# A change to a kernel

A Trainium2 kernel in raw Bass. Each change is traced through the code before it is run; then its result is given, and at the end why.

## The inputs

From the reference program:

~~~python
D_MODEL = 1024
BATCH = 1
SEQ = 512
DEPTH = 2
CHUNK = 64
N_MIXERS = 4
RMS_EPS = 1e-6
A_HEADS = 16
A_HEAD_DIM = D_MODEL // A_HEADS
A_WIDTH = A_HEADS * A_HEAD_DIM
A_LEFT_CHUNKS = 8
A_BAND = (A_LEFT_CHUNKS + 1) * CHUNK
A_MAX_REL = 256
A_REL_SIZE = (CHUNK - 1) + A_MAX_REL + 1
SG_FF = 6 * D_MODEL
SG_HALF = SG_FF // 2
SG_GROUPS = 8
SG_WINDOW = 128
GLA_HEADS = 4
GLA_KEY_WIDTH = D_MODEL // 2
GLA_VALUE_WIDTH = D_MODEL
GLA_DK = GLA_KEY_WIDTH // GLA_HEADS
GLA_DV = GLA_VALUE_WIDTH // GLA_HEADS
GLA_GATE_RANK = 16
GLA_TAU = 16.0
GLA_IN_WIDTH = 2 * GLA_KEY_WIDTH + 2 * GLA_VALUE_WIDTH + GLA_GATE_RANK
SB_HEADS = 16
SB_HEAD_DIM = D_MODEL // SB_HEADS
SB_WIDTH = SB_HEADS * SB_HEAD_DIM
SB_BLOCK = 128
FFN_HIDDEN = 4 * D_MODEL
DEPTH_2 = 1
ATTN_WIDTH = 512
N_HEADS = 8
HEAD_DIM = 64
N_KV_GROUPS = 2
HEADS_PER_GROUP = N_HEADS // N_KV_GROUPS
KV_WIDTH = N_KV_GROUPS * HEAD_DIM
CMP_LEN = 32
CMP_STRIDE = 16
CMP_HIDDEN = 256
SEL_BLOCK = 64
SEL_TOPN = 16
def setup_inputs(seed=0):
    out = dict(first_inputs(seed))
    for name, value in second_inputs(seed + 1).items():
        if name != "x":
            out[name + "_2"] = value
    return out
def setup_inputs(seed=0):
    import zlib
    import numpy as np
    out = dict(_drawn_inputs(seed))
    spreads = {}
    factors = {'norm_mix': 3.529,
     'a_q_gain': 8.0,
     'a_k_gain': 8.0,
     'a_rel_bias': 3.118,
     'b_v_gain': 6.637,
     'b_b_s': 5.618,
     'b_ada_2': 8.0,
     'norm_g_2': 8.0,
     'q_norm_g_2': 8.0,
     'k_cmp_norm_g_2': 21.679,
     'k_slc_norm_g_2': 8.0,
     'k_win_norm_g_2': 8.0,
     'cmp_pos_k_2': 8.0,
     'cmp_pos_v_2': 8.0,
     'cmp_w1_k_2': 6.278,
     'cmp_w2_k_2': 6.613,
     'ssm_a_re_2': 64.0,
     'ssm_a_im_2': 64.0,
     'ssm_log_dt_2': 64.0,
     'ssm_b_re_2': 64.0,
     'ssm_b_im_2': 64.0,
     'ssm_c_re_2': 64.0,
     'ssm_c_im_2': 64.0,
     'glu_w_2': 3.521,
     'glu_b_2': 200.0}
    for name, (base, spread) in spreads.items():
        noise = np.random.default_rng([zlib.crc32(name.encode()), seed]).standard_normal(out[name].shape)
        drawn = base * np.exp(spread * noise) if base else spread * noise
        out[name] = __import__('jax').numpy.asarray(drawn.astype(out[name].dtype))
    for name, factor in factors.items():
        out[name] = (out[name] * factor).astype(out[name].dtype)
    return out
~~~

## The kernel

This version passes the check below. Parts that the changes do not touch are left out, as marked.

~~~python
import concourse.bass as bass
from concourse import mybir
from concourse.alu_op_type import AluOpType as ALU
from contextlib import ExitStack
import math
F32 = mybir.dt.float32
F32R = mybir.dt.float32r
ACT = mybir.ActivationFunctionType
AX = mybir.AxisListType
P = 128
T = 512
D = 1024
KT = D // P
TT = T // P
HT = T // 2
# ... lines 16 to 30 left out
S_FFN1 = S_BUO + N_BUO
S_HQ = S_FFN1 + N_FFN
S_HKV = S_HQ + 2
# ... lines 34 to 41 stand in the diff
ADA2_TILES = 24
N_ADA = 2 * ADA_TILES + ADA2_TILES
ADA_FIRST = 12
# ... lines 45 to 47 left out
A_HEADS, HD = 16, 64
SG_HALF, SG_GROUPS = 3072, 8
H_HEADS, H_GROUPS, N_BR = 8, 2, 3
CMP_N, CMP_PAD = 31, 32
G_ALL, CH, ST, L = 32, 16, 64, 8
NCH = T // L
GB = 8
# ... lines 55 to 60 left out
def program(nc, I, out, tab_d, tz_d):
    ctx = ExitStack()
    with ctx:
        sems = {}
        def sem(name):
            if name not in sems:
                sems[name] = ctx.enter_context(nc.semaphore(name))
            return sems[name]
        def sb(name, shape, dt=F32):
            return ctx.enter_context(nc.sbuf_tensor(name, shape, dt))
        ARENA = nc.sbuf_base + 31 & ~31
        placed = [0]
        def at(name, offset, shape, dt=F32):
            size = 4 * math.prod(shape[1:])
            assert ARENA + offset + size <= nc.sbuf_usable_end, (name, offset, size)
            return nc.alloc_sbuf_tensor_at(name, shape, dt, offset=ARENA + offset)
        def seq(name, shape, dt=F32):
            o = placed[0]
            placed[0] += 4 * math.prod(shape[1:]) + 31 & ~31
            return at(name, o, shape, dt)
        K = 1024
        placed[0] = 109 * K
# ... lines 83 to 94 left out
        ident = seq("ident", [P, P])
# ... lines 96 to 101 left out
        neg_max = seq("neg_max", [P, 8])
        row_sum = seq("row_sum", [P, 8])
        row_inv = seq("row_inv", [P, 8])
# ... lines 105 to 134 left out
        za = at("za", 0, [P, 4, T])
        zs = at("zs", 8 * K, [P, 4, T])
        uT = at("uT", 16 * K, [P, 4, T])
        hq = at("hq", 24 * K, [P, 4, T])
# ... lines 139 to 147 stand in the diff
        h_qr = at("h_qr", 56 * K, [P, TT, 512])
        h_kn = at("h_kn", 64 * K, [P, TT, 256])
# ... lines 150 to 152 left out
        crT = at("crT", 72 * K, [P, 2, T])
        bl_hi = at("bl_hi", 76 * K, [P, 16, 2 * CMP_PAD], F32R)
# ... lines 155 to 167 stand in the diff
        kg_b = seq("kg_b", [P, 4, HD])
        wg = seq("wg", [P, KT, 24])
# ... lines 170 to 175 stand in the diff
        kcsq = seq("kcsq", [CMP_PAD, H_GROUPS, HD])
# ... lines 177 to 184 stand in the diff
        s5_tab = seq("s5_tab", [P, TAB_W])
        PAR = ["xr", "th", "kk", "r1", "sn", "cs", "h2", "nr", "d2", "fr", "fs", "t1", "t2", "t3", "er", "ei"]
        par = {x: seq("s5_" + x, [P, GB]) for x in PAR}
# ... lines 188 to 207 left out
        def tables(tile):
            cut = parts(tile, TAB)
            return {name: v if name == "r8" else v.rearrange("p (g n) -> p g n", g=GB) for name, v in cut.items()}
        s5_i = parts(s5_in, dict(ar=GB, ai=GB, dt=GB, Bo=GB * CH, Bx=GB * CH, Co=GB * CH, Cx=GB * CH, sgn=2))
        s5_i = {n: v.rearrange("p (g c) -> p g c", c=CH) if n[0] in "BC" else v for n, v in s5_i.items()}
# ... lines 213 to 219 stand in the diff
        v_b = at("v_b", 44 * K, [P, GB, NCH])
        v_c = at("v_c", 90 * K, [P, GB, NCH])
        wst = at("wst", 88 * K, [P, GB, NCH])
# ... lines 223 to 230 left out
        ps = [ctx.enter_context(nc.psum_tensor(f"ps{b}", [P, 512], F32)) for b in range(8)]
        block = ctx.enter_context(nc.Block())
        class Count:
# ... lines 234 to 238 left out
            def add(self, name, n=1):
                self.at[name] = self.at.get(name, 0) + n
                return self(name)
            def base(self, name):
# ... lines 243 to 252 left out
        def ps_of(c):
            return ps[c.base("bank") % 8]
        def wait(eng, name, value):
            if not isinstance(value, int) or value > 0:
# ... lines 257 to 263 stand in the diff
                self.starts, self.uses = starts, uses
            def use(self, s):
                return self.starts.index(s) if s in self.starts else None
            def copy(self, s):
# ... lines 268 to 276 stand in the diff
            for i in range(4):
                sp.dma_start(ada_first[:, q * i:q * (i + 1), :], I["ada"][q * i:q * (i + 1)].rearrange("k p d -> p k d"))\
# ... lines 279 to 294 left out
        def _(gp):
            for s in range(2):
                gp.dma_start(cond[:, s, :], I["c"][s:s + 1, :].to_broadcast([P, D])).then_inc(sem("c_in"), 16)
# ... lines 298 to 305 left out
            gp.wait_ge(sem("acc_free"), 4 + 4 * len(A_WALK))
# ... lines 307 to 313 left out
            def s5_tables(layer):
# ... lines 315 to 318 left out
                for b in range(2):
# ... lines 320 to 330 left out
                    gp.wait_ge(sem("tab_done"), blk + 1)
                    gp.dma_start(tab_d[blk], s5_tab[:]).then_inc(sem("s5_stored"), 16)
                    ada(k + per + middle + 2, k + 2 * per + (0 if b else 2))
            gp.wait_ge(sem("slab_used"), S_FFN0)
            s5_tables(0)
            gp.wait_ge(sem("slab_used"), S_BV)
            gp.wait_ge(sem("s5_stored"), 16 * (L + 1) * 2)
            gp.dma_start(b_ws[:], I["b_ws"]).then_inc(sem("bws_in"), 16)
            gp.dma_start(b_bs[:], I["b_bs"][0:1].to_broadcast([P, SG_GROUPS, P])).then_inc(sem("bws_in"), 16)
            ada(64, 2 * ADA_TILES)
            gp.wait_ge(sem("slab_used"), S_FFN1)
            s5_tables(1)
            gp.wait_ge(sem("ada_used"), N_ADA)
            gp.wait_ge(sem("s5_stored"), 16 * (L + 1) * NBLK)
            small = [("h_cmask", h_cmask), ("h_flag", h_flag), ("cos", cos), ("sin", sin), ("qg_b", qg_b), ("kg_b", kg_b),
                     ("wg", wg), ("posT", posT), ("w2c", w2c), ("kcg_b", kcg_b), ("h_mask", h_mask), ("glu_b", glu_b)]
            for name, tile in small:
# ... lines 348 to 356 stand in the diff
                gp.dma_start(Tz[b % 2][:], tz_d[b]).then_inc(sem(f"tab_in{b % 2}"), 16)
        @block.tensor
        def _(pe):
            c = Count()
            mm = nc.tensor.matmul
            def bank(full=False):
                wait(pe, "acc_free", c("bank", -7))
                b = ps_of(c)
                c.add("bank")
                return b
# ... lines 367 to 371 left out
            def slab_t(x, nk=KT, tiles=2, ready=None, first=True, final=True, after=None, banks=None, n=T):
                s = c.base("slab") % 2
                wait(pe, "lo_done", c("slab", 1))
                for m in range(tiles):
                    b = banks[m] if banks else bank()
                    for k in range(nk):
                        if ready and m == 0:
                            pe.wait_ge(sem(ready[0]), c(ready[1], k + 1))
                        cols = slice((k * tiles + m) * P, (k * tiles + m + 1) * P)
                        last = three(b[:, 0:n], (w_hi[s][:, cols], w_lo[s][:, cols]), (x[0](k), x[1](k)),
                                     first and k == 0, final and k == nk - 1)
                    last.then_inc(sem("slab_used" if m == tiles - 1 else "acc_full"), 1)
                    if after:
                        after(m)
                if ready:
                    c.add(ready[1], nk)
                c.add("slab")
            def tile_of(hi, lo):
                return (lambda k: hi[:, k, :]), (lambda k: lo[:, k, :])
            H = tile_of(h_hi, h_lo)
            def panel_natural():
                bs = [bank() for _ in range(TT)]
                for half in range(2):
                    s = c.base("slab") % 2
                    wait(pe, "lo_done", c("slab", 1))
                    for t in range(TT):
                        ts = slice(t * P, (t + 1) * P)
# ... lines 399 to 410 left out
            def sums(half):
# ... lines 412 to 415 left out
                for t in range(2):
                    ts = slice(HT * half + t * P, HT * half + (t + 1) * P)
# ... lines 418 to 420 left out
            def spread(half):
                n, _, b = norm_banks[half]
                pe.wait_ge(sem("acc_free"), n)
# ... lines 424 to 434 left out
            def half_tiles(x, half, ready, beside):
                for j in range(2):
                    s = (c.base("slab") + j) % 2
                    wait(pe, "lo_done", c("slab", 1 + j))
                    for m in range(2):
                        b = bank()
                        for k in range(KT):
                            ready(k)
                            cols, ts = slice((k * 2 + m) * P, (k * 2 + m + 1) * P), slice(HT * half, HT * half + HT)
# ... lines 444 to 497 left out
            def transposes(src, signal, parts=P):
                b, col = bank(), 0
                for a in src:
                    w = a.shape[0]
                    last = nc.tensor.transpose(b[0:a.shape[-1], col:col + w], a, ident[0:w, 0:w])
                    col += w
                last.then_inc(sem(signal), 1)
# ... lines 505 to 536 left out
            def side(plan, s, pair):
                u = plan.use(s)
                if u is None:
                    return
                sl = c.base("slab") % 2
                if plan.slab(s):
                    wait(pe, "lo_done", c("slab", 1))
                wait(pe, "side_free", base[0])
                base[0] += 1
                for k in range(KT):
                    o, w, x, move = pair(u, k, sl)
                    last = three(o, w, x, k == 0, k == KT - 1, weights_move=move)
                last.then_inc(sem("slab_used" if u % plan.uses == plan.uses - 1 else "acc_full"), 1)
                if u % plan.uses == plan.uses - 1:
                    c.add("slab")
# ... lines 552 to 602 left out
            pe.wait_ge(sem("acc_free"), c("bank"))
            def score_a(u):
                h, it = u
# ... lines 606 to 609 left out
                    pe.wait_ge(sem("side_free"), 2 * TT)
# ... lines 611 to 652 left out
            transposes([gT[:, t * P:(t + 1) * P] for t in range(TT)], "gates_turned")
            slab_t(H)
# ... lines 655 to 665 stand in the diff
                for half in range(2):
                    s = c.base("slab") % 2
                    wait(pe, "lo_done", c("slab", 1))
# ... lines 669 to 674 left out
                def turn(m, kind=kind):
                    if m == 0:
                        pe.wait_ge(sem("hT_copied"), kind + 1)
# ... lines 678 to 712 stand in the diff
                    src = [uT[:, b, :].rearrange("p (n j) -> p j n", j=L)[:, 4 * part + j, :] for j in range(4)]
                else:
                    src = [U[:, g, :] for g in range(8)]
                col = 0
                for a in src:
                    w = a.shape[0]
# ... lines 719 to 726 stand in the diff
            def states(blk):
                t = tables(s5_t[blk % 2])
# ... lines 729 to 759 left out
        def _(act):
            c = Count()
            A = nc.scalar.activation
            def split():
                n = c.base("split")
                if c.reg is None and n >= N_SLABS:
                    return
                s = n % 2
                act.wait_ge(sem(f"raw_in{s}"), (c("split", -s) if c.reg is None else c("split", -s)) * 8 + 16)
                wait(act, "slab_used", c("split", -1))
                A(w_hi[s][:], w_raw[:, s, :], ACT.Copy).then_inc(sem("hi_done"), 1)
                c.add("split")
            def full(m, tiles=2):
# ... lines 773 to 779 left out
            def skip_t(tiles=2):
                split()
                c.add("full", tiles - 1)
                c.add("bank", tiles)
                c.add("slab")
# ... lines 785 to 803 left out
            def square(o, half):
                act.wait_ge(sem("acc_free"), c("bank"))
                i = o if half is None else o + 3 * half
                ts = slice(0, T) if half is None else slice(HT * half, HT * half + HT)
# ... lines 808 to 845 left out
            SHIFT = 0, 24, 48, 72, 96
# ... lines 847 to 853 left out
                        act.wait_ge(sem("acc_free"), c("bank"))
# ... lines 855 to 861 left out
            def side(plan, s, place):
                if plan.slab(s):
                    split()
                u = plan.copy(s)
                if u is not None:
                    if u % plan.uses == plan.uses - 1:
                        c.add("slab")
                        act.wait_ge(sem("slab_used"), c("slab"))
                    else:
                        act.wait_ge(sem("acc_full"), c.add("full"))
                    o = place(u)
                    A(o, ps[7][:, 0:o.shape[-1]], ACT.Copy).then_inc(sem("side_free"), 1)
            def u_copy(b, part):
                act.wait_ge(sem("u_full"), 3 * b + part + 1)
                if part < 2:
                    o = U[:, :, 64 * part:64 * part + 64].rearrange("n g (j c) -> n j g c", c=CH)
                    A(o, ps[7][0:NCH, :].rearrange("n (j g c) -> n j g c", j=4, g=8), ACT.Copy).then_inc(sem("side_free"), 1)
                else:
                    A(UT[:, GB * b:GB * b + GB, :], ps[7][:].rearrange("p (g n) -> p g n", n=NCH), ACT.Copy).then_inc(sem("side_free"), 1)
# ... lines 881 to 966 left out
                act.wait_ge(sem("acc_free"), c("bank", -behind))
                A(hid_hi[:, g % 4, ts], relu2[:, g % 2, 0:HT], ACT.Copy).then_inc(sem("hid_hi_done"), 1)
            def high(g, behind):
                act.wait_ge(sem("acc_free"), c("bank", -behind))
# ... lines 971 to 992 left out
                        act.wait_ge(sem("acc_free"), c("bank"))
# ... lines 994 to 1023 left out
                        act.wait_ge(sem("acc_free"), c("bank"))
# ... lines 1025 to 1045 left out
            A(rstd[:, 0:16], stat[:, 0:16], ACT.Sqrt, bias=eps[:], scale=1.0 / HD).then_inc(sem("h_std"), 1)
# ... lines 1047 to 1051 left out
            A(h_gts[:], h_gts[:], ACT.Sigmoid).then_inc(sem("gts_done"), 1)
            c.add("bank", 10)
            for kind in range(2):
# ... lines 1055 to 1057 left out
                c.add("bank", 2)
                skip_t()
                act.wait_ge(sem("hdn_copied"), kind + 1)
# ... lines 1061 to 1077 stand in the diff
                    act.wait_ge(sem("y_mm"), 2 * blk + q + 1)
                    o = y_nat[blk // 2][:, blk % 2, :, 64 * q:64 * q + 64].rearrange("n i (g c) -> n g i c", c=CH)
                    A(o, ps_of(c)[0:NCH, :].rearrange("n (g i c) -> n g i c", g=4, i=L), ACT.Gelu_apprx_tanh).then_inc(sem("yn_gelu"), 1)
                    c.add("bank")
            for ct in range(4):
                act.wait_ge(sem("yt_done"), ct + 1)
                A(y_hi[:, ct, :], yT[:, ct, :], ACT.Copy).then_inc(sem("y_hi_done"), 1)
                c.add("bank")
            split()
            for m in range(4):
                b = full(m, 4)
                if m >= 2:
                    act.wait_ge(sem("acc_free"), c("bank", -2))
                A(sg_t[:, m % 2, :], b[:], ACT.Sigmoid, bias=glu_b[:, m:m + 1]).then_inc(sem("sg_done"), 1)
                act.wait_ge(sem("mx_done"), m + 1)
                A(h_hi[:, 4 + m, :], mx_t[:, m % 2, :], ACT.Copy).then_inc(sem("mix_hi"), 1)
# ... lines 1094 to 1097 left out
        def _(dve):
            c = Count()
            V = nc.vector
            tt, ts_, stt, cp = V.tensor_tensor, V.tensor_scalar, V.scalar_tensor_tensor, V.tensor_copy
            def step(ins, *more):
                for i in (ins, *more):
                    i.then_inc(sem("dve_step"), 1)
                    c.add("step")
                dve.wait_ge(sem("dve_step"), c("step"))
            def split():
                n = c.base("split")
                if c.reg is None and n >= N_SLABS:
                    return
                s = n % 2
                dve.wait_ge(sem("hi_done"), c("split", 1))
                tt(w_lo[s][:], w_raw[:, s, :], w_hi[s][:].bitcast(F32), ALU.subtract).then_inc(sem("lo_done"), 1)
                c.add("split")
            def full(m, tiles=2):
# ... lines 1116 to 1122 left out
            def free(ins, n=1):
                ins.then_inc(sem("acc_free"), n)
            def freed():
                dve.wait_ge(sem("acc_free"), c("bank"))
            def ada(n, which):
                for _ in range(n):
# ... lines 1129 to 1135 left out
                    V.tensor_tensor_reduce(out=w, in0=w, in1=cond[:, which, :], scale=1.0, scalar=0.0, op0=ALU.mult, op1=ALU.add,
                                           accum_out=mod_s[:, o:o + 1]).then_inc(sem("ada_used"), 1)
# ... lines 1138 to 1155 left out
            def add_square(o, half=None):
                n, i = c.base("tails") - 1, o + 3 * (half or 0)
                ts = slice(0, T) if half is None else slice(HT * half, HT * half + HT)
# ... lines 1159 to 1161 left out
            def residual_half(g, o, half):
                b = full(o % 2 if half else 0)
                ts = slice(HT * half, HT * half + HT)
# ... lines 1165 to 1192 left out
            SHIFT = 0, 24, 48, 72, 96
# ... lines 1194 to 1598 left out
            def half(tile, k, between=lambda: None):
                split()
                for m in range(2):
                    b = full(m)
                    free(cp(tile[:, 2 * k + m, :], b[:]))
                    if m == 0:
                        between()
                c.add("slab")
            def blocks(kind):
                ins = []
# ... lines 1609 to 1618 left out
            def split_blocks(kind):
                step(cp(bl_hi[:], bl[:]))
                tt(bl_lo[:], bl[:], bl_hi[:].bitcast(F32), ALU.subtract).then_inc(sem("bl_done"), 1)
                dve.wait_ge(sem("bl_done"), kind + 1)
            half(crT, 0)
            dve.wait_ge(sem("gates_turned"), 1)
            free(cp(h_gts[:], ps_of(c)[:, 0:TT * 24].rearrange("p (t n) -> p t n", n=24)))
# ... lines 1626 to 1642 stand in the diff
                c.add("slab")
                if kind == 0:
# ... lines 1645 to 1651 left out
                V.engine_nop().then_inc(sem("hT_copied"), 1)
                if kind == 0:
                    split_blocks(1)
                def turned():
                    dve.wait_ge(sem("hT_turned"), kind + 1)
                    free(cp(hdn[:, kind, :, :], ps_of(c)[:, 0:4 * CMP_PAD].rearrange("p (m n) -> p m n", m=2)))
# ... lines 1658 to 1705 stand in the diff
                    if i >= 2:
                        dve.wait_ge(sem("hx_done"), i - 1)
                    tt(h_gate[:, i % 2, :], ps_of(c)[:], za[:, i, :], ALU.mult).then_inc(sem("hxo_gated"), 1)
                    c.add("bank")
                if i:
                    dve.wait_ge(sem("hxo_hi"), i)
                    free(V.engine_nop())
                    tt(o_lo[:, i - 1, :], h_gate[:, (i - 1) % 2, :], o_hi[:, i - 1, :].bitcast(F32), ALU.subtract).then_inc(sem("hx_done"), 1)
# ... lines 1714 to 1719 left out
            for blk in range(NBLK):
# ... lines 1721 to 1738 left out
                tt(v_b[:, :, 1:], wst[:, :, 0:NCH - 1], t["Ei"][:, :, 0:NCH - 1], ALU.mult).then_inc(sem("st_done"), 1)
            y_free(NBLK - 1)
            for ct in range(4):
                dve.wait_ge(sem("yt_full"), ct + 1)
                cp(yT[:, ct, :].rearrange("p (n i) -> p i n", i=L), ps_of(c)[:].rearrange("p (i n) -> p i n", n=NCH)).then_inc(sem("yt_done"), 1)
                dve.wait_ge(sem("yt_done"), ct + 1)
                free(V.engine_nop())
                c.add("bank")
# ... lines 1747 to 1752 stand in the diff
                if m >= 2:
                    dve.wait_ge(sem("mix_lo"), m - 1)
                free(tt(mx_t[:, m % 2, :], sg_t[:, m % 2, :], yT[:, m, :], ALU.mult))
                freed()
                tt(mx_t[:, m % 2, :], mx_t[:, m % 2, :], zs[:, m, :], ALU.mult).then_inc(sem("mx_done"), 1)
                dve.wait_ge(sem("mix_hi"), m + 1)
                tt(h_lo[:, 4 + m, :], mx_t[:, m % 2, :], h_hi[:, 4 + m, :].bitcast(F32), ALU.subtract).then_inc(sem("mix_lo"), 1)
            c.add("slab")
            for s in range(4):
                split()
                for m in range(2):
                    o = 2 * s + m
                    b = full(m)
                    stt(xT[:, o, :], b[:], mod[:, 112 + o:113 + o], xT[:, o, :], ALU.mult, ALU.add).then_inc(sem("x_final"), 1)
# ... lines 1767 to 1769 left out
def kernel(**inputs):
# ... lines 1771 to 1776 left out
        K, N = w.shape
        return w.reshape(K // 512, 4, 128, N // 512, 512).transpose(3, 0, 2, 1, 4).reshape(-1, 128, SLAB)
    def transposed(w):
        K, N = w.shape
        return w.reshape(8, 128, N // 256, 256).transpose(2, 1, 0, 3).reshape(-1, 128, SLAB)
    def down(w, parts):
        return [transposed(x) for x in np.split(w, parts, axis=0)]
# ... lines 1784 to 1792 left out
    q, kcr, vcr, ksl, vsl, kwn, vwn, z_a, g_br, u, z_s = (w[:, cols[i]:cols[i + 1]] for i in range(11))
    heads = lambda m, n: m.reshape(m.shape[0], 8, n)[:, order].reshape(m.shape[0], 8 * n)
    w_out = a["w_out_2"][0]
# ... lines 1796 to 1807 stand in the diff
    A = {"slabs": slabs, "ada": np.concatenate([ada(a["ada_w"][0]), ada(a["ada_w"][1]), ada(a["w_ada_2"][0])]),
         "xT": a["x"][0].T.reshape(KT, 128, T).transpose(1, 0, 2), "ident": np.eye(128),
# ... lines 1810 to 1812 left out
         "aqk_g": np.stack([np.tile(a["a_q_gain"][0], 2), np.tile(a["a_k_gain"][0], 2)], 1),
         "bv_g": col(a["b_v_gain"][0]), "c": np.concatenate([a["c"], a["c_2"]])}
    p, y = np.arange(128)[:, None], np.arange(T)[None, :]
    bias = a["a_rel_bias"][0][:, np.clip(p - y + 384, -63, 256) + 63]
# ... lines 1817 to 1822 left out
    A["h_cmask"] = tiles(np.where(np.arange(CMP_PAD)[None, :] * 16 + 31 <= t[:, None], 0.0, -BIG))
    A["h_cmask"][:, :, CMP_N] = -BIG
    A["h_flag"] = tiles((t >= 31)[:, None])[:, :, 0]
# ... lines 1826 to 1838 left out
    half = np.repeat([-1.0, 1.0], 64)
# ... lines 1840 to 1851 left out
    arrays, I = {}, {}
# ... lines 1853 to 1855 left out
        I[name] = nc.dram_tensor(f"in_{name}", v.shape, F32, kind="ExternalInput").ap()
# ... lines 1857 to 1863 left out
~~~

## The check

Each version is built for the chip and then run in the instruction-level simulator with its race detector on. The run must end, and the outputs must be finite and agree with the reference within bounds. A version can fail by a data race, a semaphore race, a deadlock, NaN or inf, wrong values, a read of memory that it has not written, or a refusal by the build. The simulator fills memory that was never written with NaN and refuses most reads of bytes that still belong to an earlier tile.

## Change 1, to the kernel above

~~~diff
--- before.py
+++ after.py
@@ -34,8 +34,8 @@
 S_HCR = S_HKV + 2
 S_HCK = S_HCR + 2
 S_HCV = S_HCK + 3
-S_HU = S_HCV + 4
-S_HGLU = S_HU + 2
+S_HZ = S_HCV + 3
+S_HGLU = S_HZ + 3
 S_HOUT = S_HGLU + 1
 N_SLABS = S_HOUT + 4
 ADA_TILES = 48
@@ -139,9 +139,8 @@
         hqr = at("hqr", 32 * K, [P, 4, T])
         hk = at("hk", 40 * K, [P, 2, T])
         hv = at("hv", 44 * K, [P, TT, 256])
-        h_p = at("h_p", 48 * K, [P, 4, T])
-        h_pt = at("h_pt", 56 * K, [P, 3, T])
-        h_s = at("h_s", 62 * K, [P, 3, T])
+        h_p = at("h_p", 48 * K, [P, 5, T])
+        h_pt = at("h_pt", 58 * K, [P, 3, T])
         h_o = at("h_o", 72 * K, [P, TT, 512])
         h_qn = at("h_qn", 48 * K, [P, TT, 512])
         h_sq = at("h_sq", 56 * K, [P, TT, 512])
@@ -155,13 +154,17 @@
         bl_lo = at("bl_lo", 80 * K, [P, 16, 2 * CMP_PAD], F32R)
         bl = at("bl", 84 * K, [P, 16, 2 * CMP_PAD])
         h_mask = at("h_mask", 88 * K, [P, T])
+        c_s = at("c_s", 90 * K, [P, TT * H_GROUPS * CMP_PAD])
+        c_pt = at("c_pt", 91 * K, [P, 2, P])
+        vblk = at("vblk", 92 * K, [P, 4, HD])
         placed[0] = 93 * K
         h_cmask = seq("h_cmask", [P, TT, CMP_PAD])
         h_gts = seq("h_gts", [P, TT, N_BR * H_HEADS])
         h_flag = seq("h_flag", [P, TT])
-        kcT = seq("kcT", [P, CMP_PAD])
-        vc = seq("vc", [CMP_PAD, H_GROUPS, HD])
-        wbr = seq("wbr", [P, 4])
+        kblk = seq("kblk", [P, H_GROUPS * CMP_PAD])
+        c_m = seq("c_m", [P, TT, H_GROUPS])
+        c_w = seq("c_w", [P, TT, H_GROUPS])
+        h_w = seq("h_w", [P, 2, 2, H_GROUPS])
         cos = seq("cos", [P, TT, 32])
         sin = seq("sin", [P, TT, 32])
         qg_b = seq("qg_b", [P, HD])
@@ -170,6 +173,7 @@
         wg_hi = seq("wg_hi", [P, KT, 24], F32R)
         wg_lo = seq("wg_lo", [P, KT, 24], F32R)
         posT = seq("posT", [P, 2, 32])
+        c_t = at("c_t", placed[0], [P, TT * H_GROUPS, HD])
         w2c = seq("w2c", [P, 2, 2, HD])
         hdn = seq("hdn", [P, 2, 2, 2 * CMP_PAD])
         kcn = seq("kcn", [CMP_PAD, H_GROUPS, HD])
@@ -177,8 +181,10 @@
         kcg_b = seq("kcg_b", [CMP_PAD, HD])
         kst = seq("kst", [CMP_PAD, 4])
         glu_b = seq("glu_b", [P, 4])
+        U = at("U", placed[0], [NCH, GB, L * CH])
         gT = seq("gT", [N_BR * H_HEADS, T])
         hT = seq("hT", [2 * CMP_PAD, 2, 256])
+        h_q4 = seq("h_q4", [P, 4, HD])
         assert placed[0] <= 109 * K, placed
         placed[0] = 44 * K
         s5_in = seq("s5_in", [P, S5_IN])
@@ -213,7 +219,6 @@
         tab = tables(s5_tab)
         s5_t = at("s5_t0", 125 * K, [P, TAB_W]), at("s5_t1", 16 * K, [P, TAB_W])
         Tz = at("Tz0", 125 * K + 4 * TAB_W, [P, GB, L * CH]), at("Tz1", 16 * K + 4 * TAB_W, [P, GB, L * CH])
-        U = at("U", 68 * K, [NCH, GB, L * CH])
         UT = at("UT", 80 * K, [P, G_ALL, NCH])
         y_nat = at("y_nat0", 0, [NCH, 2, L, P]), at("y_nat1", 72 * K, [NCH, 2, L, P])
         v_a = at("v_a", 42 * K, [P, GB, NCH])
@@ -257,7 +262,7 @@
                 eng.wait_ge(sem(name), value)
         A_WALK = [("p", 0), ("p", 1), ("x", 0), ("p", 2), ("x", 1), ("p", 3), ("x", 2), ("v", 0), ("x", 3)]
         UNITS_A = [(h, it) for h in range(A_HEADS) for it in range(TT)]
-        UNITS_H = [(i, g, it, br) for i in range(4) for g in range(H_GROUPS) for it in range(TT) for br in range(N_BR)]
+        UNITS_H = [(i, it, br, g) for i in range(4) for it in range(TT) for br in (1, 2) for g in range(H_GROUPS)]
         NUA, NUH = len(UNITS_A), len(UNITS_H)
         class Side:
             def __init__(self, starts, uses):
@@ -268,9 +273,16 @@
                 return self.use(s - 1)
             def slab(self, s):
                 return s in self.starts[::self.uses]
-        SIDE_A, SIDE_H = Side([4 * u for u in range(2 * TT)], TT), Side([22 * u for u in range(4)], 2)
-        U_STEPS = {start + d: (b, part) for b, start in enumerate(SIDE_H.starts) for part, d in enumerate((4, 8, 12))}
-        U_USES = len(U_STEPS)
+        SIDE_A, SIDE_H = Side([4 * u for u in range(2 * TT)], TT), Side([1, 11, 22, 33, 44, 55], 2)
+        KCT_STEP = 4
+        U_STEPS = {step: (n // 3, n % 3) for n, step in enumerate((15, 16, 17, 19, 20, 21, 24, 25, 26, 28, 29, 30))}
+        CMP_STEPS = {step: (n // 3, n % 3) for n, step in enumerate((6, 9, 13, 23, 27, 31, 35, 38, 41, 46, 50, 57))}
+        CMP_ADD = {16 * i + 22: i for i in range(4)}
+        ZA_STEP = SIDE_H.starts[1] + 2
+        H_USES = sorted([*SIDE_H.starts, KCT_STEP, *U_STEPS, *CMP_STEPS])
+        H_READ = len(SIDE_A.starts) + 1 + H_USES.index(SIDE_H.starts[-1]) + 1
+        ZA_READ = len(SIDE_A.starts) + 1 + H_USES.index(SIDE_H.starts[1]) + 1
+        SIDE_ALL = len(SIDE_A.starts) + 1 + len(H_USES)
         @block.sync
         def _(sp):
             q = ADA_FIRST // 4
@@ -348,9 +360,9 @@
                 gp.dma_start(tile[:], I[name]).then_inc(sem("h_in"), 16)
             for b in range(NBLK):
                 if b == 0:
-                    gp.wait_ge(sem("side_free"), len(SIDE_A.starts) + len(SIDE_H.starts) + U_USES)
+                    gp.wait_ge(sem("side_free"), H_READ)
                 elif b == 1:
-                    gp.wait_ge(sem("ho_done"), NUH)
+                    gp.wait_ge(sem("h_added"), 4)
                 else:
                     gp.wait_ge(sem("y_mm"), 2 * (b - 1))
                 gp.dma_start(s5_t[b % 2][:], tab_d[b]).then_inc(sem(f"tab_in{b % 2}"), 16)
@@ -655,11 +667,11 @@
             pe.wait_ge(sem("hq_done"), 1)
             for i in range(4):
                 transposes([h_qn[:, t, i * P:(i + 1) * P] for t in range(TT)], "hx_full")
-            for i in range(4):
-                transposes([h_qr[:, t, i * P:(i + 1) * P] for t in range(TT)], "hx_full")
             pe.wait_ge(sem("hk_done"), 1)
             for i in range(2):
                 transposes([h_kr[:, t, i * P:(i + 1) * P] for t in range(TT)], "hx_full")
+            for i in range(4):
+                transposes([h_qr[:, t, i * P:(i + 1) * P] for t in range(TT)], "hx_full")
             for kind in range(2):
                 pe.wait_ge(sem("bl_done"), kind + 1)
                 b = bank()
@@ -678,35 +690,20 @@
                         transposes([hT[:, kind, j * P:(j + 1) * P] for j in range(2)], "hT_turned")
                 slab_t(H, after=turn)
             pe.wait_ge(sem("hdn_done"), 2)
-            b = bank()
+            pe.wait_ge(sem("acc_free"), c("bank"))
+            wait(pe, "side_free", base[0])
+            base[0] += 1
             for kind in range(2):
                 for g in range(H_GROUPS):
                     for m in range(2):
                         col = (kind * 2 + g) * HD
-                        last = mm(b[0:CMP_PAD, col:col + HD], hdn[:, kind, m, g * CMP_PAD:(g + 1) * CMP_PAD], w2c[:, kind, m, :],
+                        last = mm(ps[7][0:CMP_PAD, col:col + HD], hdn[:, kind, m, g * CMP_PAD:(g + 1) * CMP_PAD], w2c[:, kind, m, :],
                                   start=m == 0, stop=m == 1)
             last.then_inc(sem("kc_full"), 1)
-            slab_t(H)
-            pe.wait_ge(sem("kcn_done"), 1)
-            transposes([kcn[:].rearrange("n g d -> n (g d)")], "kct_full")
-            pe.wait_ge(sem("acc_free"), c("bank"))
-            def score_h(u):
-                i, g, it, br = u
-                r, ts = slice(HD * g, HD * g + HD), slice(it * P, (it + 1) * P)
-                if br == 0:
-                    return hq[r, i, ts], kcT[r, :], CMP_PAD
-                return hqr[r, i, ts], hk[r, br - 1, 0:P * (it + 1)], P * (it + 1)
-            def value_h(u, j):
-                i, g, it, br = u
-                return vc[:, g, :] if br == 0 else hv[:, j, (br - 1) * P + g * HD:(br - 1) * P + (g + 1) * HD]
             def pair_h(u, k, sl):
                 cols = slice((2 * k + u % 2) * P, (2 * k + u % 2 + 1) * P)
                 return ps[7][:], (w_hi[sl][:, cols], w_lo[sl][:, cols]), (h_hi[:, k, :], h_lo[:, k, :]), False
-            def beside_h(s):
-                side(SIDE_H, s, pair_h)
-                if s not in U_STEPS:
-                    return
-                b, part = U_STEPS[s]
+            def turn_u(b, part):
                 pe.wait_ge(sem("side_free"), base[0])
                 base[0] += 1
                 if part < 2:
@@ -719,8 +716,63 @@
                     last = nc.tensor.transpose(ps[7][0:a.shape[-1], col:col + w], a, ident[0:w, 0:w])
                     col += w
                 last.then_inc(sem("u_full"), 1)
-            attention(UNITS_H, score_h, value_h, "h", beside_h)
-            pe.wait_ge(sem("ho_done"), NUH)
+            def compressed(i, part):
+                pe.wait_ge(sem("side_free"), base[0])
+                base[0] += 1
+                if part == 0:
+                    for it in range(TT):
+                        last = mm(ps[7][:, 64 * it:64 * it + 64], hq[:, i, it * P:(it + 1) * P], kblk[:], start=True, stop=True)
+                    last.then_inc(sem("c_full"), 1)
+                elif part == 1:
+                    pe.wait_ge(sem("c_exp"), i + 1)
+                    for h in range(2):
+                        last = nc.tensor.transpose(ps[7][:, h * P:(h + 1) * P], c_s[:, h * P:(h + 1) * P], ident[:])
+                    last.then_inc(sem("c_turned"), 1)
+                else:
+                    for h in range(2):
+                        last = mm(ps[7][:, 256 * h:256 * h + 256], c_pt[:, h, :], vblk[:], start=True, stop=True)
+                    last.then_inc(sem("c_out"), 1)
+            for s in range(NUH + 4):
+                if s < NUH and s % 2 == 0:
+                    i, it, br, _ = UNITS_H[s]
+                    n, ts = P * (it + 1), slice(it * P, (it + 1) * P)
+                    if s >= 4:
+                        pe.wait_ge(sem("hs_done"), s - 2)
+                    for g in range(H_GROUPS):
+                        r = slice(HD * g, HD * g + HD)
+                        last = mm(ps[(s + g) % 4][:, 0:n], hqr[r, i, ts], hk[r, br - 1, 0:n], start=True, stop=True)
+                    last.then_inc(sem("hs_full"), 1)
+                u = s - 3
+                if 0 <= u < NUH:
+                    n = P * (UNITS_H[u][1] + 1)
+                    pe.wait_ge(sem("hp_ready"), u + 1)
+                    if u >= 2:
+                        pe.wait_ge(sem("hpt_ready"), u - 1)
+                    for j in range(0, n, P):
+                        last = nc.tensor.transpose(ps[4 + u % 2][:, j:j + P], h_p[:, u % 5, j:j + P], ident[:])
+                    last.then_inc(sem("ht_full"), 1)
+                u = s - 4
+                if 0 <= u < NUH:
+                    i, it, br, g = UNITS_H[u]
+                    pe.wait_ge(sem("hpt_ready"), u + 1)
+                    if u % 4 == 0 and u >= 8:
+                        pe.wait_ge(sem("ho_done"), u // 4 - 1)
+                    o, vc = ps[6][:, (u % 8) * HD:(u % 8 + 1) * HD], slice((br - 1) * P + g * HD, (br - 1) * P + (g + 1) * HD)
+                    for j in range(it + 1):
+                        last = mm(o, h_pt[:, u % 3, j * P:(j + 1) * P], hv[:, j, vc], start=j == 0, stop=j == it)
+                    last.then_inc(sem("ho_full"), 1)
+                side(SIDE_H, s, pair_h)
+                if s == KCT_STEP:
+                    pe.wait_ge(sem("kcn_done"), 1)
+                    pe.wait_ge(sem("side_free"), base[0])
+                    base[0] += 1
+                    nc.tensor.transpose(ps[7][:, 0:CMP_PAD], kcn[:].rearrange("n g d -> n (g d)"), ident[0:CMP_PAD, 0:CMP_PAD])\
+                      .then_inc(sem("kct_full"), 1)
+                if s in U_STEPS:
+                    turn_u(*U_STEPS[s])
+                if s in CMP_STEPS:
+                    compressed(*CMP_STEPS[s])
+            pe.wait_ge(sem("h_added"), 4)
             for i in range(4):
                 transposes([h_o[:, t, i * P:(i + 1) * P] for t in range(TT)], "hxo_full")
             pe.wait_ge(sem("side_free"), base[0])
@@ -1061,17 +1113,44 @@
                 A(hdn[:, kind, :, :], hdn[:, kind, :, :], ACT.Gelu_apprx_tanh).then_inc(sem("hdn_done"), 1)
             act.wait_ge(sem("kc_red"), 1)
             A(kst[:, 0:2], kst[:, 0:2], ACT.Sqrt, bias=eps[0:CMP_PAD, :], scale=1.0 / HD).then_inc(sem("kc_std"), 1)
-            skip_t()
-            c.add("bank", 2)
-            act.wait_ge(sem("z_copied"), 1)
-            A(za[:], za[:], ACT.Silu).then_inc(sem("z_done"), 1)
-            A(zs[:], zs[:], ACT.Silu).then_inc(sem("z_done"), 1)
-            attention(UNITS_H, lambda u: CMP_PAD if u[3] == 0 else P * (u[2] + 1), "h", SIDE_H,
-                      lambda u: uT[:, u, :])
+            def place_z(u):
+                return za[:, 2 + u, :] if u < 2 else zs[:, u - 2, :]
+            for s in range(NUH + 3):
+                side(SIDE_H, s, place_z)
+                if s - 1 in U_STEPS:
+                    u_copy(*U_STEPS[s - 1])
+                if s - 1 in CMP_STEPS and CMP_STEPS[s - 1][1] == 1:
+                    i = CMP_STEPS[s - 1][0]
+                    act.wait_ge(sem("c_turned"), i + 1)
+                    if i:
+                        act.wait_ge(sem("c_out"), i)
+                    A(c_pt[:].rearrange("p a b -> p (a b)"), ps[7][:, 0:256], ACT.Copy).then_inc(sem("side_free"), 1)
+                if s - 2 in CMP_STEPS and CMP_STEPS[s - 2][1] == 0:
+                    act.wait_ge(sem("c_sub"), CMP_STEPS[s - 2][0] + 1)
+                    A(c_s[:], c_s[:], ACT.Exp).then_inc(sem("c_exp"), 1)
+                if s == ZA_STEP:
+                    act.wait_ge(sem("side_free"), ZA_READ)
+                    A(za[:], za[:], ACT.Silu).then_inc(sem("za_done"), 1)
+                u = s - 3
+                if 0 <= u < NUH:
+                    n = P * (UNITS_H[u][1] + 1)
+                    act.wait_ge(sem("ht_full"), u + 1)
+                    if u >= 3:
+                        act.wait_ge(sem("ho_full"), u - 2)
+                    A(h_pt[:, u % 3, 0:n], ps[4 + u % 2][:, 0:n], ACT.Copy).then_inc(sem("hpt_ready"), 1)
+                if s < NUH:
+                    n = P * (UNITS_H[s][1] + 1)
+                    act.wait_ge(sem("hs_done"), s + 1)
+                    if s % 4 == 0 and s >= 8:
+                        act.wait_ge(sem("hw_done"), s // 4 - 1)
+                    A(h_p[:, s % 5, 0:n], h_p[:, s % 5, 0:n], ACT.Exp, bias=neg_max[:, s % 8:s % 8 + 1], scale=-1.0,
+                      accum_out=row_sum[:, s % 8:s % 8 + 1]).then_inc(sem("hp_ready"), 1)
             for i in range(4):
                 act.wait_ge(sem("hxo_gated"), i + 1)
                 A(o_hi[:, i, :], h_gate[:, i % 2, :], ACT.Copy).then_inc(sem("hxo_hi"), 1)
                 c.add("bank")
+            act.wait_ge(sem("side_free"), SIDE_ALL)
+            A(zs[:], zs[:], ACT.Silu).then_inc(sem("zs_done"), 1)
             for blk in range(NBLK):
                 c.add("bank", 2)
                 for q in range(2):
@@ -1626,17 +1705,21 @@
             c.add("bank")
             freed()
             V.engine_nop().then_inc(sem("gates_copied"), 1)
-            step(V.memset(bl[:], 0.0))
+            step(V.memset(bl[:], 0.0), V.memset(kblk[:], 0.0), V.memset(vblk[:], 0.0))
             blocks(0)
             split_blocks(0)
-            half(za, 0)
-            for i in range(8):
+            half(uT, 0)
+            for i in range(4):
                 dve.wait_ge(sem("hx_full"), i + 1)
-                free(ts_((hq if i < 4 else hqr)[:, i % 4, :], ps_of(c)[:], HD ** -0.5, None, ALU.mult))
+                free(ts_(hq[:, i, :], ps_of(c)[:], HD ** -0.5, None, ALU.mult))
                 c.add("bank")
             for i in range(2):
-                dve.wait_ge(sem("hx_full"), 9 + i)
+                dve.wait_ge(sem("hx_full"), 5 + i)
                 free(cp(hk[:, i, :], ps_of(c)[:]))
+                c.add("bank")
+            for i in range(4):
+                dve.wait_ge(sem("hx_full"), 7 + i)
+                free(ts_(hqr[:, i, :], ps_of(c)[:], HD ** -0.5, None, ALU.mult))
                 c.add("bank")
             for kind in range(2):
                 split()
@@ -1658,48 +1741,88 @@
                     c.add("bank")
                     freed()
                     V.engine_nop().then_inc(sem("hdn_copied"), 1)
-                half(za if kind == 0 else zs, 1 - kind, turned)
+                half(uT if kind == 0 else za, 1 - kind, turned)
             dve.wait_ge(sem("kc_full"), 1)
-            b = ps_of(c)
-            c.add("bank")
-            step(cp(kcn[:], b[0:CMP_PAD, 0:2 * HD].rearrange("n (g d) -> n g d", d=HD)),
-                 cp(vc[:], b[0:CMP_PAD, 2 * HD:4 * HD].rearrange("n (g d) -> n g d", d=HD)))
-            free(tt(kcsq[:], kcn[:], kcn[:], ALU.mult))
-            freed()
+            kc = ps[7][0:CMP_PAD, :].rearrange("n (k g d) -> n k g d", k=4, d=HD)
+            step(cp(kcn[:], kc[:, 0, :, :]), *[cp(vblk[CMP_PAD * r:CMP_PAD * (r + 1), r, :], kc[:, 1, r % 2, :]) for r in range(4)])
+            V.engine_nop().then_inc(sem("side_free"), 1)
+            step(tt(kcsq[:], kcn[:], kcn[:], ALU.mult))
             V.tensor_reduce(kst[:, 0:2], kcsq[:], AX.X, ALU.add).then_inc(sem("kc_red"), 1)
-            dve.wait_ge(sem("kc_std"), 1)
-            step(V.reciprocal(kst[:, 2:4], kst[:, 0:2]))
-            step(tt(kcn[:], kcn[:], kst[:, 2:4].unsqueeze(2).to_broadcast([CMP_PAD, 2, HD]), ALU.mult))
-            tt(kcn[:], kcn[:], kcg_b[:].unsqueeze(1).to_broadcast([CMP_PAD, 2, HD]), ALU.mult).then_inc(sem("kcn_done"), 1)
-            half(zs, 1)
-            freed()
-            V.engine_nop().then_inc(sem("z_copied"), 1)
-            dve.wait_ge(sem("kct_full"), 1)
-            free(cp(kcT[:], ps_of(c)[:, 0:CMP_PAD]))
-            c.add("bank")
             dve.wait_ge(sem("gts_done"), 1)
-            def mask_h(u):
-                i, g, it, br = u
-                return h_cmask[:, it, :] if br == 0 else h_mask[:, P * (TT - 1 - it):T]
-            def combine_h(u, unit):
-                i, g, it, br = unit
-                hp = 2 * i + g
-                w = wbr[:, u % 4:u % 4 + 1]
-                step(stt(w, row_inv[:, u % 8:u % 8 + 1], h_flag[:, it:it + 1] if br == 0 else 1.0,
-                         h_gts[:, it, N_BR * hp + br:N_BR * hp + br + 1], ALU.mult, ALU.mult))
-                dve.wait_ge(sem("ho_full"), u + 1)
-                o, p_ = h_o[:, it, hp * HD:(hp + 1) * HD], ps[5 + u % 2][:, 0:HD]
-                if br == 0:
-                    ins = ts_(o, p_, w, None, ALU.mult)
-                else:
-                    dve.wait_ge(sem("ho_done"), u)
-                    ins = stt(o, p_, w, o, ALU.mult, ALU.add)
-                ins.then_inc(sem("ho_done"), 1)
-            attention(UNITS_H, lambda u: CMP_PAD if u[3] == 0 else P * (u[2] + 1), mask_h, combine_h, "h", SIDE_H)
-            c.add("slab", 2)
-            c.add("full", 2)
-            dve.wait_ge(sem("z_done"), 2)
-            dve.wait_ge(sem("ho_done"), NUH)
+            for s in range(NUH + 7):
+                if s < NUH:
+                    it = UNITS_H[s][1]
+                    n = P * (it + 1)
+                    dve.wait_ge(sem("hs_full"), s // 2 + 1)
+                    if s >= 5:
+                        dve.wait_ge(sem("ht_full"), s - 4)
+                    V.tensor_tensor_reduce(out=h_p[:, s % 5, 0:n], in0=ps[s % 4][:, 0:n], in1=h_mask[:, P * (TT - 1 - it):T], scale=-1.0,
+                                           scalar=3e38, op0=ALU.add, op1=ALU.min, accum_out=neg_max[:, s % 8:s % 8 + 1])\
+                     .then_inc(sem("hs_done"), 1)
+                if SIDE_H.slab(s):
+                    split()
+                if s == 2:
+                    dve.wait_ge(sem("kc_std"), 1)
+                    step(V.reciprocal(kst[:, 2:4], kst[:, 0:2]))
+                    step(tt(kcn[:], kcn[:], kst[:, 2:4].unsqueeze(2).to_broadcast([CMP_PAD, 2, HD]), ALU.mult))
+                    tt(kcn[:], kcn[:], kcg_b[:].unsqueeze(1).to_broadcast([CMP_PAD, 2, HD]), ALU.mult).then_inc(sem("kcn_done"), 1)
+                if s == KCT_STEP + 1:
+                    dve.wait_ge(sem("kct_full"), 1)
+                    step(*[cp(kblk[HD * g:HD * g + HD, CMP_PAD * g:CMP_PAD * (g + 1)], ps[7][HD * g:HD * g + HD, 0:CMP_PAD])
+                           for g in range(H_GROUPS)])
+                    V.engine_nop().then_inc(sem("side_free"), 1)
+                if s - 1 in CMP_STEPS:
+                    i, part = CMP_STEPS[s - 1]
+                    cs = c_s[:].rearrange("p (j n) -> p j n", n=CMP_PAD)
+                    cm, cw = c_m[:].rearrange("p t g -> p (t g)"), c_w[:].rearrange("p t g -> p (t g)")
+                    if part == 0:
+                        dve.wait_ge(sem("c_full"), i + 1)
+                        if i:
+                            dve.wait_ge(sem("c_turned"), i)
+                        step(tt(c_s[:].rearrange("p (t g n) -> p t g n", t=TT, n=CMP_PAD),
+                                ps[7][:, 0:256].rearrange("p (t g n) -> p t g n", t=TT, n=CMP_PAD),
+                                h_cmask[:].unsqueeze(2).to_broadcast([P, TT, H_GROUPS, CMP_PAD]), ALU.add))
+                        V.engine_nop().then_inc(sem("side_free"), 1)
+                        step(V.tensor_reduce(cm, cs, AX.X, ALU.max))
+                        tt(cs, cs, cm.unsqueeze(2).to_broadcast([P, TT * H_GROUPS, CMP_PAD]), ALU.subtract).then_inc(sem("c_sub"), 1)
+                    elif part == 1:
+                        dve.wait_ge(sem("c_exp"), i + 1)
+                        step(V.tensor_reduce(cm, cs, AX.X, ALU.add))
+                        step(V.reciprocal(cw, cm))
+                        step(tt(c_w[:], c_w[:], h_flag[:].unsqueeze(2).to_broadcast([P, TT, H_GROUPS]), ALU.mult))
+                        step(tt(c_w[:], c_w[:], h_gts[:, :, 6 * i:6 * i + 6].rearrange("p t (g b) -> p t g b", b=N_BR)[:, :, :, 0], ALU.mult))
+                    else:
+                        dve.wait_ge(sem("c_out"), i + 1)
+                        if i:
+                            dve.wait_ge(sem("h_added"), i)
+                        step(tt(c_t[:], ps[7][:].rearrange("p (j d) -> p j d", d=HD),
+                                cw.unsqueeze(2).to_broadcast([P, TT * H_GROUPS, HD]), ALU.mult))
+                        V.engine_nop().then_inc(sem("side_free"), 1)
+                q = (s - 6) // 4
+                if s >= 6 and s % 4 == 2 and q < NUH // 4:
+                    i, it = UNITS_H[4 * q][0:2]
+                    dve.wait_ge(sem("hp_ready"), 4 * q + 4)
+                    h4 = slice(4 * (q % 2), 4 * (q % 2) + 4)
+                    step(V.reciprocal(row_inv[:, h4], row_sum[:, h4]))
+                    tt(h_w[:, q % 2, :, :], row_inv[:, h4].rearrange("p (b g) -> p b g", g=H_GROUPS),
+                       h_gts[:, it, 6 * i:6 * i + 6].rearrange("p (g b) -> p b g", b=N_BR)[:, 1:N_BR, :], ALU.mult).then_inc(sem("hw_done"), 1)
+                q = (s - 8) // 4
+                if s >= 8 and s % 4 == 0 and q < NUH // 4:
+                    i, it = UNITS_H[4 * q][0:2]
+                    dve.wait_ge(sem("hw_done"), q + 1)
+                    dve.wait_ge(sem("ho_full"), 4 * q + 4)
+                    step(tt(h_q4[:], ps[6][:, 256 * (q % 2):256 * (q % 2) + 256].rearrange("p (j d) -> p j d", d=HD),
+                            h_w[:, q % 2, :, :].rearrange("p b g -> p (b g)").unsqueeze(2).to_broadcast([P, 4, HD]), ALU.mult))
+                    tt(h_o[:, it, i * P:(i + 1) * P].rearrange("p (g d) -> p g d", d=HD), h_q4[:, 0:2, :], h_q4[:, 2:4, :], ALU.add)\
+                      .then_inc(sem("ho_done"), 1)
+                    dve.wait_ge(sem("ho_done"), q + 1)
+                if s in CMP_ADD:
+                    i = CMP_ADD[s]
+                    tt(h_o[:, :, i * P:(i + 1) * P], h_o[:, :, i * P:(i + 1) * P],
+                       c_t[:].rearrange("p (t g) d -> p t (g d)", g=H_GROUPS), ALU.add).then_inc(sem("h_added"), 1)
+            c.add("slab", 3)
+            c.add("full", 3)
+            dve.wait_ge(sem("za_done"), 1)
             for i in range(5):
                 if i < 4:
                     dve.wait_ge(sem("hxo_full"), i + 1)
@@ -1747,6 +1870,7 @@
                 dve.wait_ge(sem("y_hi_done"), ct + 1)
                 tt(y_lo[:, ct, :], yT[:, ct, :], y_hi[:, ct, :].bitcast(F32), ALU.subtract).then_inc(sem("y_lo_done"), 1)
             split()
+            dve.wait_ge(sem("zs_done"), 1)
             for m in range(4):
                 full(m, 4)
                 dve.wait_ge(sem("sg_done"), m + 1)
@@ -1796,12 +1920,12 @@
     w_out = np.concatenate([w_out[:512].reshape(8, 64, D)[order].reshape(512, D), w_out[512:]])
     glu = a["glu_w_2"][0].reshape(4, 128, 512).transpose(1, 0, 2).reshape(1, 128, SLAB)
     a_in = a["a_w_in"][0]
-    za = transposed(heads(z_a, 64))
+    za, us = transposed(heads(z_a, 64)), transposed(u)
     slabs = np.concatenate([natural(a_in[:, :2560]), transposed(a_in[:, 2560:]), transposed(a["a_w_out"][0])] + ffn(0)
                            + [natural(b_in[:, SG_HALF:])] + b_slabs + ffn(1)
                            + [natural(heads(q, 64)), natural(np.concatenate([ksl, kwn, vsl, vwn], 1)),
-                              transposed(np.concatenate([kcr, vcr], 1)), za[:1]] + down(a["cmp_w1_k_2"][0], 2) + [za[1:]]
-                           + down(a["cmp_w1_v_2"][0], 2) + [transposed(z_s), transposed(u), glu, transposed(w_out)])
+                              transposed(np.concatenate([kcr, vcr], 1)), us[:1]] + down(a["cmp_w1_k_2"][0], 2) + [us[1:]]
+                           + down(a["cmp_w1_v_2"][0], 2) + [za, transposed(z_s), glu, transposed(w_out)])
     assert slabs.shape == (N_SLABS, 128, SLAB), slabs.shape
     col = lambda v: v.reshape(-1, 128).T
     ada = lambda m: m.T.reshape(-1, 128, D)
~~~

### Trace

1. Hunks in order.
- Constants: `S_HZ = S_HCV + 3`, `S_HGLU = S_HZ + 3`.
- SBUF: h_p has five slots at 48K, h_pt moves to 58K, h_s is gone. New c_s, c_pt and vblk sit at 90K, 91K and 92K. New kblk, c_m, c_w, h_w and h_q4; c_t overlays w2c/hdn; U overlays gT/hT.
- Plans: UNITS_H has only branches 1 and 2; SIDE_H has six units; step sets U_STEPS, CMP_STEPS and CMP_ADD; thresholds H_READ, ZA_READ and SIDE_ALL.
- GpSimd: table loads wait on side_free or h_added.
- PE: k transposes before qr, kc into ps[7], a hand-written loop over ps[0..3], ps[4..5], ps[6] and ps[7].
- ACT: matching loop, Silu split into za_done and zs_done.
- DVE: uT filled early, matching loop, batched combine, compressed branch, zs_done wait.
- Host: slab order.

2. Slabs. After S_HCV come two w1_v slabs and za[0] (3), then za[1], zs[0], zs[1] (3), then glu. `half(uT if kind == 0 else za, 1 - kind, turned)` takes us[1], then za[0]. Side units 0..5 fill za[2], za[3], zs[0..3] through place_z. Three splits at s=1, 22, 44 match `c.add("slab", 3)`. The counts agree.

3. Space. h_p takes 10K, 48K to 58K; h_pt 6K, to 64K. c_s, c_pt and vblk take 1K each, ending at 93K. The seq list from 93K: 1280 bytes through h_w, then cos/sin 1024, qg_b 256, kg_b 1024, wg trio 2304, posT 256, giving 6144. w2c+hdn add 2048, kcn+kcsq 1024, kcg_b 256, kst+glu_b 64, giving 9536. gT+hT add 4096 and h_q4 1024, giving 14656 of 16384. c_t is 2048 bytes, exactly w2c+hdn. U is 4096, exactly gT+hT, so h_q4 is untouched. Placement is sound.

4. Bank counts. PE loses kc, two slab banks and kct (4). ACT loses skip_t's 2 and `c.add("bank", 2)`; DVE loses 1+2+1. All shift by 4. Before the loop PE has waited `acc_free` at c("bank"), so fixed banks are free.

5. Are the ps[7] uses serial? Uses are 1, 4, 6, 9, 11, 13, 15, 16, 17 and so on, 31 distinct steps; SIDE_ALL = 8+1+31 = 40. ZA_READ = 9+5 = 14, reached by ACT's own copy at s=12, before s=13. H_READ = 39, the copy of unit 5 at s=56; only use 57 follows and it reads c_pt/vblk. Each use waits for the previous copy through base[0].

6. Could the loops deadlock? PE s=4 wants kcn_done, made at DVE s=2. DVE s=5 wants hs_full 3 (PE s=4) and ht_full 1 (PE s=3). PE s=9 wants c_exp 1: ACT s=8, from c_sub at DVE s=7. Value u at PE s=u+4 wants hpt_ready u+1, made by ACT at s=u+3. PE s=22 waits for the `lo_done` that DVE's split at s=1 raises, and its score is issued first, so DVE 22 and ACT 22 proceed. ACT s=8 wants hw_done 1, from DVE s=6. At the end DVE reaches s=70, where CMP_ADD gives h_added 4. The waits point to an earlier iteration, or within the same one to work that needs only what is issued before the wait.

7. Slot reuse. Score banks: `hs_done` ≥ s-2 covers units s-4 and s-3. h_p: `ht_full` ≥ s-4 covers unit s-5. h_pt: ho_full ≥ u-2 covers u-3. Transpose bank: hpt_ready ≥ u-1 covers u-2. row_sum at s=8 waits hw_done 1, so group 0 has been read. These are whole-bank or whole-slot handovers.

8. Compressed branch. Scores land at 64*it + 32*g + n, which is c_s's (t g n). A transposed half puts block r=(t%2)*2+g on partitions 32r, and vblk holds kc[:,1,r%2] there, zero elsewhere after the memset. Output column 256h+64r equals (t g) d. c_t for i=0..3 is ready at DVE 14, 32, 42, 58, before the adds at 22, 38, 54, 70; h_o for i is complete at 16i+20. c_t reuse waits h_added. The `vblk[:]` operand is 3-D against a 2-D output of 256 elements; counts agree, and the Trainium skill does not say that the rank must match. Values hold.

9. U, uT and tables. uT is complete before PE's acc_free wait. U's part 2 transpose waits for part 1's copy; the next block's copy waits u_full after that read. Tz1/s5_t1 over uT/hq/hqr and the start of hk load at h_added 4, after every reader. za is free before y_nat0 is written, since ACT passed hxo_gated 4.

10. Bank ps[6]. PE writes `ps[6][:, (u % 8) * HD:(u % 8 + 1) * HD]`, so units 0..3 take columns 0..255 and 4..7 columns 256..511 of one 2 KiB bank. DVE reads `ps[6][:, 256 * (q % 2):...]` after ho_full 4q+4. The PE wait is `if u % 4 == 0 and u >= 8: ... ho_done, u // 4 - 1`. Does anything hold unit 4 while group 0 is read? At u=4 there is no ho_done wait; its only wait is hpt_ready 5, from ACT. DVE at s=8 waits ho_full 4 and starts reading; PE at s=8 writes unit 4 into columns 256..319.

11. Is there an indirect order? Unit 4 needs ht_full 5, hp_ready 5 and hs_done 5, all signalled by DVE before iteration 8. The read is in DVE iteration 8, signalled only by ho_done 1. PE first waits for ho_done 1 at u=8. So writes of units 4..7 are unordered with the read of group 0. A middle trip: u=32 waits ho_done 7 (groups 0..6), while group 7, units 28..31, may still be being read. Bytes are disjoint, since group 7 is in the upper half and u=32 in the lower, but the bank and all four quadrants are the same. The Trainium skill's PSUM page says such a TensorE write with a VectorE read collides even at disjoint columns, and asks for guarding by bank × quadrant. The removed combine read `ps[5 + u % 2]`, alternating banks.

12. Ranking. Deadlock, space, layout and byte-level reuse closed. The remaining fault is the missing order on ps[6], met first around unit 4 beside group 0's combine and repeating for every group. The forecast is a PSUM bank conflict reported as a race. Doubt remains because the bytes are disjoint, and a detector working by bytes alone would let it through.

Verdict before the run: it fails with a data race (chance of passing: 46 in 100).

### Result

The version failed with a data race.

~~~text
PsumBankConflict: PSUM bank conflict (core 0): DVE READ(ps6) and the earlier PE WRITE(ps6) both use PSUM bank 6, partitions 0-31, and nothing orders them: the earlier instruction is PE instruction #7577 and engine DVE is only synchronized with PE instructions through #7573.
Prior Instruction I-9276 :  PE Matmult out=[dt.float32@ps6_set+256:[[512, 128], [1, 64]]] in=[dt.float32@hv_111_set+256:[[1024, 128], [1, 64]], dt.float32@h_pt_113_set+640:[[1536, 128], [1, 128]]] start_tensor_calc=False stop_tensor_calc=True tile_size=(128, 128) tile_position=(0, 0)  update:S[ho_full]++1
Current Instruction I-16640 : DVE TensorTensor wait:S[ho_full]>=4 out=[dt.float32@h_q4_156_set:[[256, 128], [1, 256]]] in=[dt.float32@ps6_set:[[512, 128], [1, 256]], dt.float32@h_w_136_set:[[8, 128], [1, 4], [0, 64]]] op=AluOpType.mult  update:S[dve_step]++1
~~~

## Trying a fix

Steps 10 and 11 found this. The DVE TensorTensor waiting `ho_full` >= 4 is group 0's combine, known ordered only through PE #7573; PE #7577 writes `ps6_set+256`, unit 4. Group q needs `ho_done` >= q before its first write. No printed bank is spare, so a wait fits.

~~~diff
--- before.py
+++ after.py
@@ -756,6 +756,6 @@
                     i, it, br, g = UNITS_H[u]
                     pe.wait_ge(sem("hpt_ready"), u + 1)
-                    if u % 4 == 0 and u >= 8:
-                        pe.wait_ge(sem("ho_done"), u // 4 - 1)
+                    if u % 4 == 0 and u >= 4:
+                        pe.wait_ge(sem("ho_done"), u // 4)
                     o, vc = ps[6][:, (u % 8) * HD:(u % 8 + 1) * HD], slice((br - 1) * P + g * HD, (br - 1) * P + (g + 1) * HD)
                     for j in range(it + 1):
~~~

Every group's combine now ends before PE writes `ps[6]` again. The new risk is a deadlock: PE iteration 4q+8 waits for DVE's same iteration, which needs `hs_full` from the score issued earlier in that PE iteration and otherwise older PE work. At s=44 the DVE split needs only ACT's split, whose slot PE released earlier. The other fixed banks are handed over whole. What remains is a second fault that this stop hid, in values or left-out lines. Chance of passing: 85 in 100.

The patched version passed the check.

The run bears out the wait: `ho_done` >= q before group q's first matmul cures the fault, and no second fault showed. Not run on a chip. It gives up the overlap of a group's value matmuls with the previous group's combine, which one bank cannot allow. It orders slightly more than the read of `ps[6]`, since `ho_done` rises only after the add into `h_o`.

## Why change 1 failed

The Trainium skill's PSUM page decides the case: two engines may not use one bank and quadrant at the same time, even at disjoint columns. Before the change, `combine_h` read one unit at a time from `ps[5 + u % 2]`, likely guarded in the left-out lines of `attention`. A chip would be harmed when the accesses overlap: the page gives PSUM_COLLISION, status 1004, and mostly wrong read data. Not run on a chip.

The trace in hindsight. The forecast was right, and steps 10 and 11 decided it. Three sentences of step 11 are false. Of the three signals that unit 4 needs, only `hs_done` comes from DVE: `ht_full` is signalled by PE and `hp_ready` by ACT. Unit 7 is ordered after group 0's read: its `hpt_ready` 8 comes from ACT at s=10, after ACT has waited for `hs_done` 10 at s=9, which DVE signals after its iteration 8. So `ho_done` 1 is not the only signal that follows the read, as step 11 has it. The unordered writes beside group 0 are those of units 4 to 6, so the conclusion stands.

The result settles step 12's doubt: this checker works by bank, not by bytes alone. The patched version keeps the 3-D `vblk[:]` operand of step 8, so the build and simulator accept it. Its pass also fits step 6: the score issued first in each even PE iteration before s=64 keeps the tighter `ho_done` wait there free of a deadlock. Step 9's table overlay depends on the unprinted `TAB_W`, and step 4's absolute bank counts depend on left-out lines; only the shift by 4 is printed.

To carry over. When a change packs several groups' matmul outputs into one PSUM bank for a batched VectorE read, check that a wait holds the next group's first matmul into the quadrants being read until that read ends, even where the columns differ.
